# A change to a kernel

A Trainium2 kernel in raw Bass. Each change is traced through the code before it is run; then its result is given, and at the end why.

## The inputs

From the reference program:

~~~python
D_MODEL = 1024
BATCH = 1
SEQ = 512
DEPTH = 1
DEC_BATCH = 8
DEC_SEQ = 4
PAST_LEN = 1024
PAGE_SIZE = 128
NSA_HEADS = 8
NSA_KV = 2
HEAD_DIM = 64
NSA_GROUP = NSA_HEADS // NSA_KV
NSA_W = NSA_HEADS * HEAD_DIM
CMP_STRIDE = 16
CMP_LEN = 2 * CMP_STRIDE
CMP_HID = 128
SEL_BLK = 64
SEL_TOPK = 16
WINDOW = 512
Q_BLOCK = 64
ROPE_THETA = 500000.0
ROPE_DIM = HEAD_DIM // 4
HG_HEADS = 4
HG_DK = 128
HG_DV = 128
HG_W = HG_HEADS * HG_DV
HG_CHUNK = 32
MIX_W = NSA_W + HG_W
MEM_LEN = 256
CA_HEADS = 4
CA_HD = D_MODEL // CA_HEADS
FFN_HID = -(-8 * D_MODEL // (3 * 256)) * 256
IN_SIZES = [NSA_W, 3 * NSA_HEADS] + [NSA_KV * HEAD_DIM] * 6 + [HG_W] * 4
N_IN = sum(IN_SIZES)
EPS = 1e-6
FORCE_SCORE = 1e4
NEG = -1e30
kernel_name = "hymba_nsa_hgrn2_decoder_step"
~~~

The reference program's inputs, by name, type and shape:

~~~text
x_prompt: float32 [1, 512, 1024]
x_sample: float32 [8, 4, 1024]
cache_cmp_k: float32 [1, 80, 128, 2, 64]
cache_cmp_v: float32 [1, 80, 128, 2, 64]
cache_sel_k: float32 [1, 80, 128, 2, 64]
cache_sel_v: float32 [1, 80, 128, 2, 64]
cache_win_k: float32 [1, 8, 512, 2, 64]
cache_win_v: float32 [1, 8, 512, 2, 64]
state_hgrn: float32 [1, 8, 4, 128, 128]
cache_mem_k: float32 [1, 8, 256, 4, 256]
cache_mem_v: float32 [1, 8, 256, 4, 256]
page_table: int32 [8, 8]
mem_prompt: float32 [1, 256, 1024]
norm_mix: float32 [1, 1024]
w_in: float32 [1, 1024, 3352]
cmp_pe_k: float32 [1, 32, 64]
cmp_w1_k: float32 [1, 2048, 128]
cmp_w2_k: float32 [1, 128, 64]
cmp_pe_v: float32 [1, 32, 64]
cmp_w1_v: float32 [1, 2048, 128]
cmp_w2_v: float32 [1, 128, 64]
nsa_out_norm: float32 [1, 512]
hg_lb_logits: float32 [2, 512]
hg_out_norm: float32 [1, 512]
w_out: float32 [1, 1024, 1024]
norm_ca: float32 [1, 1024]
norm_mem: float32 [1, 1024]
ca_wq: float32 [1, 1024, 1024]
ca_wk: float32 [1, 1024, 1024]
ca_wv: float32 [1, 1024, 1024]
ca_wo: float32 [1, 1024, 1024]
norm_ffn: float32 [1, 1024]
ffn_w_gate: float32 [1, 1024, 2816]
ffn_w_up: float32 [1, 1024, 2816]
ffn_w_down: float32 [1, 2816, 1024]
final_norm: float32 [1024]
~~~

## The kernel

This version passes the check below. Parts that the changes do not touch are left out, as marked.

~~~python
from contextlib import ExitStack
import numpy as np
import concourse.bass as bass
from concourse import mybir
F32 = mybir.dt.float32
F32R = mybir.dt.float32r
I32 = mybir.dt.int32
ALU = mybir.AluOpType
ACT = mybir.ActivationFunctionType
AX = mybir.AxisListType.X
P = 128
DM = 1024
KT = DM // P
SEQ = 512
DB, DS = 8, 4
NSMP = DB * DS
TOK = SEQ + NSMP
HALF = TOK // 2
QT = SEQ // P
# ... lines 20 to 22 left out
NH, NG, HD = 8, 2, 64
NR = NH // NG
GW = NG * HD
# ... lines 26 to 28 left out
WIN = 512
CHID = 128
HH, HK = 4, 128
# ... lines 32 to 36 left out
NEG = -1e30
SCALE = HD ** -0.5
CSCALE = CD ** -0.5
CSEG = PAST // STR
NCB = CSEG - 1
PSEG = SEQ // STR
NPB = PSEG - 1
C_Q, C_G, C_CK, C_SK, C_WK, C_HQ, C_HF, C_HI, C_HG = 0, 512, 536, 792, 1048, 1304, 1816, 2328, 2840
# ... lines 45 to 47 left out
RAWS, XKS = 4, 4
ROWV = 88
V_MIX, V_CA, V_MEM, V_FFN, V_FIN, V_NSA, V_HG, V_LB, V_PEK, V_PEV = 0, 8, 16, 24, 32, 40, 44, 48, 56, 72
def constants():
    f = np.float32
    rows = np.arange(P)
# ... lines 54 to 82 left out
    parts["jidx"] = np.tile(np.arange(16), (P, 1))
# ... lines 84 to 90 left out
        n += v.shape[1]
        cols.append(v.astype(f))
# ... lines 93 to 98 stand in the diff
def plan():
    ring, last, chunks = [], {}, []
    splits, free, signalled = [], [], [0]
    def item(*n):
        ring.append(n)
# ... lines 104 to 106 left out
        last[n] = len(ring) - 1
# ... lines 108 to 138 left out
    for kv in range(2):
        chunk("w1", kv)
    def tiles(x):
# ... lines 142 to 156 left out
    heads = [(i, g, r) for i in range(QT) for g in range(NG) for r in range(NR)]
# ... lines 158 to 160 left out
    for n in range(len(heads)):
        if n % 8 == 0:
            item("PTc", n // 8)
# ... lines 164 to 178 stand in the diff
    item("A", 0, 0)
    item("A", 0, 1)
# ... lines 181 to 185 left out
        half(c, 1, key=(c, "s"))
# ... lines 187 to 257 left out
    item("sum", 3)
    for tt in range(QT + 1):
# ... lines 260 to 270 stand in the diff
def bc(ap, axis, n):
    ap = ap.unsqueeze(axis)
    shape = list(ap.shape)
    shape[axis] = n
    return ap.broadcast_to(shape)
def build(nc, a, out, cat):
    ring, hold, chunk_last, chunks, splits, split_free, raws, heads = plan()
    ctx = ExitStack()
    with ctx:
        sems = {}
        def sem(name):
            if name not in sems:
                sems[name] = ctx.enter_context(nc.semaphore(name))
            return sems[name]
        base = {}
        def sb(name, cols):
            base[name] = nc.sbuf_base
            return ctx.enter_context(nc.sbuf_tensor(name, [P, cols], F32))
        RING = [ctx.enter_context(nc.psum_tensor(f"ring{k}", [P, 1024], F32)) for k in range(3)]
        HOLD = ctx.enter_context(nc.psum_tensor("hold", [P, 1024], F32))
        psum_full = sem("psum_full")
        psum_free = [sem(f"psum_free{k}") for k in range(3)]
        hold_full, hold_free = sem("hold_full"), sem("hold_free")
        X = sb("x_res", KT * TOK)[:, :].rearrange("p (k t) -> p k t", k=KT)
# ... lines 295 to 297 left out
        CST = sb("cst", sum(n for _, n in cat.values()))
        GV = sb("vectors", ROWV)
        ones = sb("ones", P)
        small = sb("small", 512)
        PGID = ctx.enter_context(nc.sbuf_tensor("page_of_partition", [P, DB], I32))
        PGROW = ctx.enter_context(nc.sbuf_tensor("page_rows", [P, DB], I32))
        RSTD = sb("rstd", TOK)
        MEAN = sb("mean_square", TOK)
        def cst(name):
            at, n = cat[name]
            return CST[:, at:at + n]
        ident = cst("ident")
# ... lines 310 to 313 left out
        def take(phase, n, first=None):
            at = top.get(phase, 0) if first is None else first
            top[phase] = at + n
            assert top[phase] <= ARENA, (phase, top[phase])
            return A[:, at:at + n]
# ... lines 319 to 323 left out
        qT = take("nsa", NR * TOK).rearrange("p (r t) -> p r t", r=NR)
        qrT = take("nsa", NR * TOK).rearrange("p (r t) -> p r t", r=NR)
        kT = take("nsa", 2 * TOK).rearrange("p (s t) -> p s t", s=2)
        vtok = take("nsa", 5 * 2 * GW).rearrange("p (t s d) -> p t s d", t=5, s=2)
        qbd = take("nsa", 512).rearrange("p (k n) -> p k n", k=2)
        gates = take("nsa", 5 * 24).rearrange("p (t n) -> p t n", t=5)
        gsmp = take("nsa", 6).rearrange("p (r n) -> p r n", r=2)
# ... lines 331 to 339 stand in the diff
        vc = take("nsa", 9 * GW).rearrange("p (b n) -> p b n", b=9)
        w2 = take("nsa", 2 * HD).rearrange("p (k n) -> p k n", k=2)
        T0 = top["nsa"]
# ... lines 343 to 351 left out
        cP = take("nsa", 992)
        PTc = qT.rearrange("p r t -> p (r t)")[:, 0:2 * 1024].rearrange("p (s n) -> p s n", s=2)
# ... lines 354 to 364 stand in the diff
                      for n in (TOK // 2, TOK // 4, SEQ // 8, SEQ // 16, SEQ // 32, SEQ // 64, SEQ // 128)]
# ... lines 366 to 369 left out
        T[0] = hF
        AP_ = take("hg", HH * SEQ).rearrange("p (h t) -> p h t", h=HH)
        AS_ = take("hg", HH * NSMP).rearrange("p (h t) -> p h t", h=HH)
# ... lines 373 to 388 left out
        mkT = take("ca", 2048, lo_at + HH * TOK).rearrange("p (k n) -> p k n", k=KT)
# ... lines 390 to 396 stand in the diff
            return nc.alloc_sbuf_tensor_at(name, [P, n], F32R, offset=at)[:, :]
        HIDH, HIDL = [rounded(n, base["arena"] + 4 * FT * TOK * x, FT * TOK).rearrange("p (k t) -> p k t", k=FT)
# ... lines 399 to 408 left out
        NTS = [None, KX[:, :, 0:TOK]]
# ... lines 410 to 417 stand in the diff
        msc = small[:, 184:186]
# ... lines 419 to 423 left out
        def wsl(name):
# ... lines 425 to 432 stand in the diff
            return XKP if CGROUPS[x][1] == 2 else (XKA, XKB)[CGROUPS[x][1]]
        def cross_in(kind, b):
            x = [load[:2] for load in CLOADS].index((kind, b))
            k = CLOADS[x][2]
            return RC[k], cload[k], 16 * sum(load[2] == k for load in CLOADS[:x + 1])
# ... lines 438 to 459 stand in the diff
        BY_ROWS, KH = ("cmp", "sel", "win", "q0", "q1", "hi0", "hi1", "wk", "wv"), KT // 2
# ... lines 461 to 469 left out
        def half_of(T, x, kk=KT, cols=P):
            return T[:, x % 2, 0:kk * cols].rearrange("p (k n) -> p k n", k=kk)
        def split_slot_free(e, x):
            if x < 2:
                return
            kind, what = split_free[x - 2]
# ... lines 476 to 479 left out
        class SplitsLo:
            def __init__(self, e, ops, first):
                self.e, self.ops, self.x = e, ops, first
            def upto(self, x):
                while self.x <= x:
                    w, kk, cols, _, _ = split_view(list(splits)[self.x])
# ... lines 486 to 492 left out
        def full(e, key):
            e.wait_ge(psum_full, ring[key] + 1)
        def evac(e, key):
            e.wait_ge(psum_free[ring[key] % 3], ring[key] // 3 + 1)
        def slot(key):
            return RING[ring[key] % 3]
        def freed(key):
            return psum_free[ring[key] % 3]
        block = ctx.enter_context(nc.Block())
        @block.tensor
        def _(pe):
            mm, tr = nc.tensor.matmul, nc.tensor.transpose
            def open_item(key):
                i = ring[key]
                if i >= 3:
                    pe.wait_ge(psum_free[i % 3], i // 3)
                return RING[i % 3]
            def open_hold(key):
                if hold[key]:
                    pe.wait_ge(hold_free, hold[key])
                return HOLD
# ... lines 514 to 627 left out
                    last.then_inc(psum_full, 1)
# ... lines 629 to 635 stand in the diff
                    last = tr(ps[:, j * rows:(j + 1) * rows], raw[0:rows, j * GW:(j + 1) * GW],
# ... lines 637 to 730 left out
            def weigh(n):
# ... lines 732 to 741 left out
                for s in range(2):
                    for k in range(i + 1):
                        at = (s * (i + 1) + k) * P
                        last = mm(o[:, 1 + s], PTb[:, n % 2, at:at + P], vtok[:, k, s, g * HD:(g + 1) * HD],
# ... lines 746 to 751 stand in the diff
            for n in range(len(heads)):
# ... lines 753 to 759 left out
                    last.then_inc(psum_full, 1)
# ... lines 761 to 804 stand in the diff
                    last = tr(ps[:, j * P:(j + 1) * P], sS[:, j * P:(j + 1) * P], ident)
                last.then_inc(psum_full, 1)
                ps = open_item(("sPT", rd, 1))
# ... lines 808 to 838 stand in the diff
            SMP_AT = (0, HH * NSMP, HH * NSMP + HH * NSMP // 2)
# ... lines 840 to 991 left out
            def sample_scores(x):
                if x == 0:
                    pe.wait_ge(sem("cross_diag"), 1)
                    open_hold(("cS",))
                for u in range(2):
                    evac(pe, ("cx", x, u))
                for kk in range(2):
                    for q in range(4):
                        at = (2 * (q % 2) + kk) * MEM
                        last = mm(HOLD[32 * q:32 * q + 32, 0:MEM], qbc[:, 2 * (x % 4) + kk, 2 * q + x // 4, :],
                                  KT4[2 * (x % 2) + q // 2][:, at:at + MEM], start=(x == 0 and kk == 0),
                                  stop=(x == 7 and kk == 1))
                last.then_inc(hold_full if x == 7 else sem("cross_keys_used"), 1)
# ... lines 1005 to 1140 left out
        def p4(ps, cols=256):
            return ps[:, 0:4 * cols].rearrange("p (t n) -> p t n", t=4)
        @block.scalar
        def _(act):
            fn = nc.scalar.activation
            step = Steps(act, "act_step")
            COPY, EXP = ACT.Copy, ACT.Exp
# ... lines 1148 to 1150 left out
            def copy_out(key, out_, in_):
                full(act, key)
                fn(out_, in_, COPY).then_inc(freed(key), 1)
# ... lines 1154 to 1259 left out
                key = ("xk", kv, group_tiles(kv, g4)[j])
# ... lines 1261 to 1304 left out
            def exps(n):
                i, g, r = heads[n]
                act.wait_ge(sem("row_max"), n + 1)
                ps, L = slot(("S", n)), (i + 1) * P
                for s in range(2):
                    at = (g * NR + r) * 3 + 1 + s
                    ins = fn(Pb[:, n % 2, s * 512:s * 512 + L], ps[:, s * 512:s * 512 + L], EXP,
                             bias=snm[:, 2 * (n % 2) + s:2 * (n % 2) + s + 1], scale=SCALE,
                             accum_out=DEN[:, i, at:at + 1])
# ... lines 1314 to 1319 left out
            for n in range(len(heads)):
# ... lines 1321 to 1323 left out
                w = 2 * (i + 1) * P
# ... lines 1325 to 1350 stand in the diff
                key = ("hf", h)
                full(act, key)
                fn(two(hK[:, h, :]), halves(slot(key)), EXP, scale=-1.0).then_inc(freed(key), 1)
# ... lines 1354 to 1548 left out
        def _(dve):
# ... lines 1550 to 1661 left out
                dve.sem_inc(sem("q_diag"), 1)
# ... lines 1663 to 1719 left out
            def row_max(n):
                i = heads[n][0]
                key = ("S", n)
                full(dve, key)
                s2 = slot(key)[:, :].rearrange("p (s n) -> p s n", s=2)
                diag = s2[:, :, i * P:(i + 1) * P]
                step(tt_(diag, diag, bc(cst("causal"), 1, 2), ALU.add))
                mx = smx[:, 2 * (n % 2):2 * (n % 2) + 2]
                step(v.tensor_reduce(mx, s2[:, :, 0:(i + 1) * P], AX, ALU.max))
                if n >= 2:
                    evac(dve, ("S", n - 2))
                ts(snm[:, 2 * (n % 2):2 * (n % 2) + 2], mx, -SCALE, None, ALU.mult).then_inc(sem("row_max"), 1)
            def mix_branches(i, g):
                dve.wait_ge(hold_full, hold[("o", i, g)] + 1)
                evac(dve, ("S", i * 8 + g * 4 + 3))
                step(v.reciprocal(rc12, DEN[:, i, g * 12:(g + 1) * 12]))
                step(tt_(rc12, rc12, gates[:, i, g * 12:(g + 1) * 12], ALU.mult))
                tt_(osum.rearrange("p (n d) -> p n d", n=12), HOLD[:, 0:768].rearrange("p (n d) -> p n d", n=12),
                    bc(rc12, 2, HD), ALU.mult).then_inc(hold_free, 1)
# ... lines 1739 to 1766 stand in the diff
                                ALU.add).then_inc(freed(key), 1)
                evac(dve, key)
# ... lines 1769 to 1803 stand in the diff
                step(v.tensor_reduce(o2, acc.rearrange("p b d -> p d b"), AX, ALU.add))
                step(ts(o2[:, 0:HD], o2[:, 0:HD], cst("isg")[:, 0:1], None, ALU.mult))
# ... lines 1806 to 1811 stand in the diff
            for n, tl in ((P, slice(0, QT)), (NSMP, slice(QT, QT + 1))):
# ... lines 1813 to 1838 left out
            def total(L):
                _, _, pairs, _ = spans(L)
# ... lines 1841 to 1858 left out
            def take_scores(L):
# ... lines 1860 to 1862 left out
                acc = past(AP_.rearrange("p h t -> p (h t)"), L).rearrange("p (x k) n -> p x k n", x=HH * QT)
# ... lines 1864 to 2103 left out
            for tt in range(1, QT, 2):
                key = ("y", tt)
                full(dve, key)
                ts(ymid[:, tt, :], slot(key)[:, :], rs5[:, tt:tt + 1], None, ALU.mult).then_inc(freed(key), 1)
        @block.gpsimd
        def _(pool):
            g = nc.gpsimd
            g.memset(ss, 0.0).then_inc(sem("sums_cleared"), 1)
            g.memset(ones[:, :], 1.0).then_inc(sem("ones"), 1)
            gather_list = [k for k in raws if gathered_tile(k)]
# ... lines 2114 to 2128 stand in the diff
            g.memset(qtok[:, QT, :], 0.0).then_inc(sem("cleared"), 1)
            g.memset(ksw[:, QT, :, :].rearrange("p s d -> p (s d)"), 0.0).then_inc(sem("cleared"), 1)
            pool.wait_ge(sem("pages_in"), 16 * NPAGE)
            pool.wait_ge(sem("cst_in"), 16)
            g.tensor_scalar(PGROW[:, :], PGID[:, :], float(PROWS), cst("page_row"), ALU.mult,
                            ALU.add).then_inc(sem("page_rows"), 1)
# ... lines 2135 to 2175 left out
            pool.wait_ge(sem("cmp_rows_out"), 32)
            pool.sem_inc(sem("t_stored"), 1)
            gather(16 - (RAWS - 1))
            pool.wait_ge(hold_full, hold[("h", 1, 0)] + 1)
            g.memset(qr0[HD:P], 0.0).then_inc(sem("q_padded"), 1)
            pool.wait_ge(sem("q0_copied"), 1)
# ... lines 2182 to 2193 stand in the diff
                    pool.wait_ge(hold_full, hold[("dSs", h - 2)] + 1)
                g.tensor_tensor(Vbd[0:NSMP, h % 2, :].rearrange("p (b e) -> p b e", b=DB),
# ... lines 2196 to 2206 left out
            for n in range(2):
                for b in range(DB):
                    rows = (WIN - DS) * GW
                    src = a["cache_win_" + "kv"[n]].rearrange("l b t g d -> (l b) (t g d)")[b, DS * GW:WIN * GW]
# ... lines 2211 to 2252 left out
        def _(sp):
            def cols(name, at, n):
                return a[name][0, :, at:at + n].rearrange("(k p) n -> p k n", p=P)
            src = {("cmp",): cols("w_in", C_CK, 256), ("sel",): cols("w_in", C_SK, 256),
# ... lines 2257 to 2274 left out
            def weights(name):
                n = chunks[name]
                if n >= WRING:
                    before_ = order[n - WRING]
                    if before_ in chunk_last:
                        sp.wait_ge(psum_full, chunk_last[before_] + 1)
                    else:
                        sp.wait_ge(sem("weights_lo"), max(x for name_, x in splits.items() if name_[:-1] == before_) + 1)
                s = src[name]
# ... lines 2284 to 2303 stand in the diff
                    sp.dma_start(XST[0:NSMP, QT, :], a["x_sample"].rearrange("b t n -> (b t) n")).then_inc(
                        sem(f"x_in{QT}"), 16)
                    sp.dma_start(CST[:, 0:P], a["tables"][:, 0:P]).then_inc(sem("ident_in"), 16)
            for name, at, rows in (("norm_mix", V_MIX, 8), ("norm_ca", V_CA, 8), ("norm_mem", V_MEM, 8),
                                   ("norm_ffn", V_FFN, 8), ("nsa_out_norm", V_NSA, 4), ("hg_out_norm", V_HG, 4)):
                sp.dma_start(VECS[at:at + rows, :], a[name][0].rearrange("(k p) -> k p", p=P)).then_inc(sem("vec_in"), 16)
            sp.dma_start(VECS[V_FIN:V_FIN + 8, :], a["final_norm"].rearrange("(k p) -> k p", p=P)).then_inc(sem("vec_in"), 16)
            sp.dma_start(VECS[V_LB:V_LB + 8, :], a["hg_lb_logits"].rearrange("l (k p) -> (l k) p", p=P)).then_inc(
                sem("vec_in"), 16)
            for n in range(2):
                sp.dma_start(VECS[V_PEK + 16 * n:V_PEK + 16 * n + 16, :], a["cmp_pe_" + "kv"[n]][0].rearrange(
                    "(k t) d -> k (t d)", t=2)).then_inc(sem("vec_in"), 16)
                sp.dma_start(w2[:, n, :], a["cmp_w2_" + "kv"[n]][0]).then_inc(sem("w2_in"), 16)
            weights(order[0])
            sp.dma_start(CST[:, P:], a["tables"][:, P:]).then_inc(sem("cst_in"), 16)
            weights(order[1])
            for n in range(NPAGE):
                sp.dma_start(PGID[n * PROWS:(n + 1) * PROWS, :],
                             bc(a["page_table"][:, n], 0, PROWS),
# ... lines 2323 to 2336 stand in the diff
            sp.wait_ge(sem("smp_o"), 2)
# ... lines 2338 to 2340 left out
            sp.wait_ge(sem("smp_o_out0"), 16 * 4)
            sp.wait_ge(sem("smp_o_out1"), 16 * 4)
            sp.dma_start(otok[0:NSMP, QT, :], scr_o).then_inc(sem("smp_o_in"), 16)
# ... lines 2344 to 2405 left out
~~~

## The check

Each version is built for the chip and then run in the instruction-level simulator with its race detector on. The run must end, and the outputs must be finite and agree with the reference within bounds. A version can fail by a data race, a semaphore race, a deadlock, NaN or inf, wrong values, a read of memory that it has not written, or a refusal by the build. The simulator fills memory that was never written with NaN and refuses most reads of bytes that still belong to an earlier tile. The race detector takes semaphore waits and drains, with what follows from them, as order. Queue order serves between TensorE's matmuls and transposes, except in the row-tile case below; on another engine it does not order a compute instruction's write after an earlier compute instruction's read, whatever the distance. It also counts as data races, when nothing orders them, two engines on one PSUM bank and 32-partition quadrant, reads included; two matmuls from different row tiles of one tiling mode into one bank and quadrant; and two Pool instructions in which different Q7 cores both read or both write the same 16 partitions, the cores being counted from each operand's start partition. A wait on an engine's compute instruction covers its earlier compute instructions. Most reads of SBUF or PSUM bytes last written under another tensor's name are refused, padding included.

## Change 1, to the kernel above

~~~diff
--- before.py
+++ after.py
@@ -93,6 +93,7 @@
     return at, np.ascontiguousarray(np.concatenate(cols, 1), dtype=f)
 CLOADS = [("k", 0, 0), ("k", 2, 1), ("k", 4, 2), ("k", 6, 3), ("k", 1, 4), ("k", 3, 5), ("k", 5, 0), ("k", 7, 1),
           ("v", 0, 2), ("v", 2, 3), ("v", 4, 4), ("v", 6, 5), ("v", 1, 0), ("v", 3, 1), ("v", 5, 2), ("v", 7, 3)]
+SMS_AT, IMP_AT = 22, 27
 CGROUPS = [(0, 2), (0, 0), (0, 1), (1, 2), (1, 0), (1, 1)]
 def group_tiles(kv, g4):
     return [8] if g4 == 2 else [4 * g4 + j for j in range(4)]
@@ -164,15 +165,21 @@
         item("PT", n)
         if n + 2 < len(heads):
             item("S", n + 2)
-    for rd in range(2):
-        item("sms", rd)
-        item("imp", rd)
-        for b in range(4):
-            item("skT", rd, b)
-        for b in range(4):
-            item("wkT", rd, b)
+        for rd in range(2):
+            if n in (SMS_AT, IMP_AT):
+                item("sms" if n == SMS_AT else "imp", rd)
+    def sample_keys(rd):
+        item("wkT", rd, 0)
+        item("wkT", rd, 1)
+        item("Sw", rd)
         item("sPT", rd, 0)
         item("sPT", rd, 1)
+    for b in range(4):
+        item("skT", 0, b)
+    sample_keys(0)
+    for b in range(4):
+        item("skT", 1, b)
+    sample_keys(1)
     for c in ("hf", "hq"):
         for n in range(2):
             by_feature(c, n)
@@ -260,11 +267,10 @@
         item("y", tt)
     hold = [("h",) + x for x in CGROUPS] + [("o", i, g) for i in range(QT) for g in range(NG)]
     for rd in range(2):
-        hold += [("Ss", rd), ("Sw", rd), ("PV", rd)]
+        hold += [("Ss", rd), ("PV", rd)]
     hold += [("As",)] + [("dSs", h) for h in range(HH)] + [("cS",), ("cO",)]
     raws = [("c", kv, n) for kv, g4 in CGROUPS for n in group_tiles(kv, g4)]
-    for rd in range(2):
-        raws += [(k, rd, b) for k in ("sk", "wk", "sv", "wv") for b in range(4)]
+    raws += [(k, rd, b) for rd in range(2) for k in ("sk", "sv") for b in range(4)]
     return ({n: i for i, n in enumerate(ring)}, {n: i for i, n in enumerate(hold)}, last,
             {n: i for i, n in enumerate(chunks)}, {n: i for i, n in enumerate(splits)}, free,
             {n: i for i, n in enumerate(raws)}, heads)
@@ -331,9 +337,8 @@
         DEN = take("nsa", 4 * 24).rearrange("p (i n) -> p i n", i=4)
         RAW = take("nsa", RAWS * 1024).rearrange("p (s n) -> p s n", s=RAWS)
         XKA = take("nsa", XKS * 1024)
-        XK = XKA.rearrange("p (s n) -> p s n", s=XKS)
-        HX = take("nsa", 2 * 504).rearrange("p (s n) -> p s n", s=2)
-        HT = take("nsa", 504)
+        HXA = take("nsa", 3 * 504)
+        HX, HT = HXA[:, 0:1008].rearrange("p (s n) -> p s n", s=2), HXA[:, 1008:1512]
         qr0 = XKA[:, 0:NR * SEQ].rearrange("p (r t) -> p r t", r=NR)
         gateT = XKA[:, 0:TOK]
         kcT = take("nsa", 9 * NCB).rearrange("p (b n) -> p b n", b=9)
@@ -354,11 +359,15 @@
         osum = take("nsa", 768)
         sS = take("nsa", 1056, T0)
         wS = take("nsa", 544)
-        cS = take("nsa", 64)
-        cPn = take("nsa", 64)
         sPT = take("nsa", 1024)
         mPT = take("nsa", 896)
         oacc = take("nsa", 384 + 128 + 64)
+        XK = [XKA[:, 0:1024], XKA[:, 1024:2048]] + [take("nsa", 1024, T0 + 4096 + x * 1024) for x in range(2)]
+        cS, cPn = [[take("nsa", 64) for _ in range(2)] for _ in range(2)]
+        norm_rows = nc.alloc_sbuf_tensor_at("norm_rows", [P, 1024], F32, offset=base["rstd"])[:, :]
+        KV = [RAW[:, x, :] for x in range(RAWS)] + [XKA[:, 2048:3072], XKA[:, 3072:4096],
+                                                    HXA[:, 0:1024], norm_rows]
+        WKV = [x.rearrange("p r t -> p (r t)")[:, 512 * b:512 * (b + 1)] for x in (qT, qrT) for b in range(4)]
         kltok = A[:, 0:HH * 640].rearrange("p (h c n) -> p h c n", h=HH, c=5)
         hi = take("hg", 5 * 512).rearrange("p (t n) -> p t n", t=5)
         T = [None] + [take("hg", HH * n).rearrange("p (h n) -> p h n", h=HH)
@@ -390,7 +399,6 @@
         mv = take("ca", 2048).rearrange("p (m n) -> p m n", m=2)
         qbc = take("ca", 2048).rearrange("p (k b n) -> p k b n", k=KT, b=DB)
         KX = take("ca", 2048).rearrange("p (s n) -> p s n", s=2)
-        norm_rows = nc.alloc_sbuf_tensor_at("norm_rows", [P, 1024], F32, offset=base["rstd"])[:, :]
         KT4 = [KX[:, 0, :], KX[:, 1, :], mst_all[:, 768:1792], norm_rows]
         crow = QC.rearrange("p k t -> p (k t)")[:, 0:DM]
         def rounded(name, at, n):
@@ -410,8 +418,11 @@
         cb, smx, snm = small[:, 0:2], small[:, 2:6], small[:, 6:10]
         pmx = small[:, 16:48]
         rc12 = small[:, 48:60]
-        smx1, snm1, sden, coef = small[:, 60:64], small[:, 64:68], small[:, 68:72], small[:, 72:76]
-        imp, drop, eqj, mn = small[:, 80:96], small[:, 96:112], small[:, 112:128], small[:, 128:130]
+        smx1, snm1, sden, coef = [[small[:, 384 + 16 * rd + x:388 + 16 * rd + x] for rd in range(2)]
+                                  for x in (0, 4, 8, 12)]
+        imp, eqj, mn = small[:, 80:96], small[:, 112:128], small[:, 128:130]
+        drop = [small[:, 416 + 16 * rd:432 + 16 * rd] for rd in range(2)]
+        fresh = [small[:, 256 + 64 * rd:320 + 64 * rd] for rd in range(2)]
         ss, rs5, sm5, t5 = small[:, 130:135], small[:, 136:141], small[:, 192:197], small[:, 198:203]
         lb, lbn, lb1 = small[:, 144:148], small[:, 148:152], small[:, 152:156]
         xmx, xnm, xden = small[:, 160:168], small[:, 168:176], small[:, 176:184]
@@ -425,8 +436,9 @@
             n = chunks[name]
             return W[:, n % WRING, :], wload[n % WRING], 16 * (n // WRING + 1)
         wload = [sem(f"weights_in{k}") for k in range(WRING)]
-        rgather = [sem(f"raw_gathered{k}") for k in range(RAWS)]
+        rgather = [sem(f"raw_gathered{k}") for k in range(2 * RAWS)]
         rload = [sem(f"raw_in{k}") for k in range(RAWS)]
+        wkv_in = [sem(f"window_in{k}") for k in range(2 * RAWS)]
         cload = [sem(f"cross_in{k}") for k in range(6)]
         sload = [sem(f"state_in{k}") for k in range(HH)]
         def block_rows(x):
@@ -438,22 +450,24 @@
         def group_bank(x):
             return HOLD[:, x % 2 * 512:x % 2 * 512 + 512]
         def gathered_tile(name):
-            return (name[0] == "c" and name[2] < 8) or name[0] in ("sk", "sv")
+            return name[0] != "c" or name[2] < 8
+        def raw_slot(name):
+            return raws[name] % RAWS if name[0] == "c" else name[2] + (RAWS if name[0] == "sv" else 0)
         def raw_count(name):
-            n = raws[name]
-            lst = list(raws)
-            c = sum(gathered_tile(lst[m]) == gathered_tile(name) for m in range(n % RAWS, n + 1, RAWS))
-            return (rgather if gathered_tile(name) else rload)[n % RAWS], 16 * c
-        def raw_free(e, n):
-            if n < RAWS:
-                return
-            k = list(raws)[n - RAWS]
-            if k[0] == "c":
-                full(e, ("xk", k[1], k[2]))
-            elif k[0] in ("sk", "wk"):
-                full(e, (k[0] + "T", k[1], k[2]))
+            same = [x for x in raws if raw_slot(x) == raw_slot(name) and gathered_tile(x) == gathered_tile(name)]
+            return (rgather if gathered_tile(name) else rload)[raw_slot(name)], 16 * (same.index(name) + 1)
+        def raw_free(e, name):
+            kind, rd, b = name
+            if kind == "c" or (kind, rd) == ("sk", 0):
+                earlier = [x for x in list(raws)[:raws[name]] if raw_slot(x) == raw_slot(name)]
+                if earlier:
+                    full(e, ("xk",) + earlier[-1][1:])
+            elif kind == "sk":
+                full(e, ("skT", 0, b))
+            elif rd == 0:
+                full(e, ("kvc", 1, 1))
             else:
-                e.wait_ge(sem("values_used"), 8 * k[1] + (4 if k[0] == "wv" else 0) + k[2] + 1)
+                e.wait_ge(sem("values_used"), 1)
         def past(ap, L):
             w = 2 * LEVELS[L]
             return ap.rearrange("p (k w) -> p k w", w=w)[:, :, w // 2:w] if L else ap
@@ -629,7 +643,7 @@
             def cmp_transpose(kv, n):
                 s, c = raw_count(("c", kv, n))
                 pe.wait_ge(s, c)
-                raw = RAW[:, raws[("c", kv, n)] % RAWS, :]
+                raw = RAW[:, raw_slot(("c", kv, n)), :]
                 rows = P if n < 8 else SEQ // 8
                 ps = open_item(("xk", kv, n))
                 for j in range(8):
@@ -746,6 +760,23 @@
                                   start=(k == 0), stop=(k == i))
                 if r == NR - 1:
                     last.then_inc(hold_full, 1)
+            def sample_compressed(rd):
+                if rd == 0:
+                    pe.wait_ge(sem("q_diag"), 2)
+                    evac(pe, ("kvc", 0, 0))
+                    evac(pe, ("kvc", 0, 1))
+                qd = [qbd[:, k, rd * P:(rd + 1) * P] for k in range(2)]
+                ps = open_item(("sms", rd))
+                for b in range(4):
+                    mm(ps[32 * b:32 * b + 32, 0:NCB], qd[0][:, 32 * b:32 * b + 32], kcT[:, 4 * rd + b, :],
+                       start=True, stop=True)
+                for s in range(2):
+                    last = mm(ps[:, 64 + 32 * s:96 + 32 * s], qd[1], kT[:, s, SEQ:TOK], start=True, stop=True)
+                last.then_inc(psum_full, 1)
+            def sample_importance(rd):
+                ps = open_item(("imp", rd))
+                pe.wait_ge(sem("smp_cmp"), rd + 1)
+                mm(ps[:, 0:64], cst("gsum"), cPn[rd], start=True, stop=True).then_inc(psum_full, 1)
             score(0)
             cmp_out(1, 1)
             score(1)
@@ -761,44 +792,46 @@
                 probs_t(n)
                 if n + 2 < len(heads):
                     score(n + 2)
+                if n in (SMS_AT, IMP_AT):
+                    for rd in range(2):
+                        sample_compressed(rd) if n == SMS_AT else sample_importance(rd)
                 if n:
                     weigh(n - 1)
             weigh(len(heads) - 1)
-            def raw_keys_t(kind, rd, b, tiles):
-                s, c = raw_count((kind, rd, b))
+            def selected_keys_t(rd, b):
+                s, c = raw_count(("sk", rd, b))
                 pe.wait_ge(s, c)
-                ps = open_item((kind + "T", rd, b))
-                for j in range(tiles):
-                    last = tr(ps[:, j * P:(j + 1) * P], RAW[:, raws[(kind, rd, b)] % RAWS, j * P:(j + 1) * P], ident)
+                ps = open_item(("skT", rd, b))
+                for j in range(8):
+                    last = tr(ps[:, j * P:(j + 1) * P], KV[b][:, j * P:(j + 1) * P], ident)
                 last.then_inc(psum_full, 1)
-            pe.wait_ge(sem("q_diag"), 2)
-            evac(pe, ("kvc", 0, 0))
-            evac(pe, ("kvc", 0, 1))
-            for rd in range(2):
-                qd = [qbd[:, k, rd * P:(rd + 1) * P] for k in range(2)]
-                ps = open_item(("sms", rd))
+            def window_keys_t(rd, p):
+                ps = open_item(("wkT", rd, p))
+                for x in range(2):
+                    b = 2 * p + x
+                    pe.wait_ge(wkv_in[b], 16 * (rd + 1))
+                    for j in range(4):
+                        last = tr(ps[:, (4 * x + j) * P:(4 * x + j + 1) * P], WKV[b][:, j * P:(j + 1) * P], ident)
+                last.then_inc(psum_full, 1)
+            def selected_scores(rd):
+                open_hold(("Ss", rd))
                 for b in range(4):
-                    mm(ps[32 * b:32 * b + 32, 0:NCB], qd[0][:, 32 * b:32 * b + 32], kcT[:, 4 * rd + b, :],
-                       start=True, stop=True)
-                for s in range(2):
-                    last = mm(ps[:, 64 + 32 * s:96 + 32 * s], qd[1], kT[:, s, SEQ:TOK], start=True, stop=True)
+                    evac(pe, ("skT", rd, b))
+                for c in range(2):
+                    for b in range(4):
+                        rows = slice(32 * b, 32 * b + 32)
+                        last = mm(HOLD[rows, c * 512:(c + 1) * 512], qbd[:, 1, rd * P + 32 * b:rd * P + 32 * b + 32],
+                                  XK[b][:, c * 512:(c + 1) * 512], start=True, stop=True)
+                last.then_inc(hold_full, 1)
+            def window_scores(rd):
+                ps = open_item(("Sw", rd))
+                for p in range(2):
+                    evac(pe, ("wkT", rd, p))
+                for b in range(4):
+                    last = mm(ps[32 * b:32 * b + 32, 0:512], qbd[:, 1, rd * P + 32 * b:rd * P + 32 * b + 32],
+                              XK[b // 2][:, b % 2 * 512:b % 2 * 512 + 512], start=True, stop=True)
                 last.then_inc(psum_full, 1)
-                ps = open_item(("imp", rd))
-                pe.wait_ge(sem("smp_cmp"), rd + 1)
-                mm(ps[:, 0:64], cst("gsum"), cPn, start=True, stop=True).then_inc(psum_full, 1)
-                for kind, tiles, hk in (("sk", 8, "Ss"), ("wk", 4, "Sw")):
-                    for b in range(5):
-                        if b < 4:
-                            raw_keys_t(kind, rd, b, tiles)
-                        if b == 1:
-                            open_hold((hk, rd))
-                        if b:
-                            evac(pe, (kind + "T", rd, b - 1))
-                            for c in range(tiles // 4):
-                                last = mm(HOLD[32 * (b - 1):32 * b, c * 512:(c + 1) * 512],
-                                          qd[1][:, 32 * (b - 1):32 * b], XK[:, (b - 1) % XKS, c * 512:(c + 1) * 512],
-                                          start=True, stop=True)
-                    last.then_inc(hold_full, 1)
+            def sample_probs_t(rd):
                 ps = open_item(("sPT", rd, 0))
                 pe.wait_ge(sem("smp_sel"), rd + 1)
                 for j in range(8):
@@ -808,31 +841,61 @@
                 pe.wait_ge(sem("smp_win"), rd + 1)
                 tr(ps[0:32, 0:P], sS[:, 1024:1056], ident)
                 tr(ps[0:32, P:2 * P], wS[:, 512:544], ident)
-                tr(ps[0:NCB, 2 * P:3 * P], cPn[:, 0:NCB], ident)
+                tr(ps[0:NCB, 2 * P:3 * P], cPn[rd][:, 0:NCB], ident)
                 for j in range(4):
                     last = tr(ps[:, (3 + j) * P:(4 + j) * P], wS[:, j * P:(j + 1) * P], ident)
                 last.then_inc(psum_full, 1)
+            def sample_out(b, br):
+                return HOLD[32 * b:32 * b + 32, br * P:(br + 1) * P]
+            def fresh_values(br):
+                for b in range(4):
+                    mm(sample_out(b, br), mPT[0:32, (br - 1) * P + 32 * b:(br - 1) * P + 32 * b + 32],
+                       vtok[0:32, QT, br - 1, :], start=True, stop=False)
+            def selected_values(rd):
                 evac(pe, ("sPT", rd, 0))
                 evac(pe, ("sPT", rd, 1))
                 open_hold(("PV", rd))
-                for br, kind, tiles in ((1, "sv", 8), (2, "wv", 4)):
+                fresh_values(1)
+                for b in range(4):
+                    s, c = raw_count(("sv", rd, b))
+                    pe.wait_ge(s, c)
+                for j in range(8):
                     for b in range(4):
-                        s, c = raw_count((kind, rd, b))
-                        pe.wait_ge(s, c)
-                        o = HOLD[32 * b:32 * b + 32, br * P:(br + 1) * P]
-                        rows = slice(32 * b, 32 * b + 32)
-                        pt = sPT if br == 1 else mPT[:, 384:896]
-                        mm(o, mPT[0:32, (br - 1) * P + 32 * b:(br - 1) * P + 32 * b + 32], vtok[0:32, QT, br - 1, :],
-                           start=True, stop=False)
-                        for j in range(tiles):
-                            last = mm(o, pt[:, j * P + 32 * b:j * P + 32 * b + 32],
-                                      RAW[:, raws[(kind, rd, b)] % RAWS, j * P:(j + 1) * P],
-                                      start=False, stop=(j == tiles - 1))
-                        last.then_inc(sem("values_used"), 1)
+                        last = mm(sample_out(b, 1), sPT[:, j * P + 32 * b:j * P + 32 * b + 32],
+                                  KV[RAWS + b][:, j * P:(j + 1) * P], start=False, stop=(j == 7))
+                last.then_inc(sem("values_used"), 1)
+            def window_values(rd):
                 for b in range(4):
-                    last = mm(HOLD[32 * b:32 * b + 32, 0:P], mPT[0:NCB, 2 * P + 32 * b:2 * P + 32 * b + 32],
-                              vc[0:NCB, 4 * rd + b, :], start=True, stop=True)
+                    mm(sample_out(b, 0), mPT[0:NCB, 2 * P + 32 * b:2 * P + 32 * b + 32], vc[0:NCB, 4 * rd + b, :],
+                       start=True, stop=True)
+                fresh_values(2)
+                for b in range(4):
+                    pe.wait_ge(wkv_in[RAWS + b], 16 * (rd + 1))
+                for j in range(4):
+                    for b in range(4):
+                        last = mm(sample_out(b, 2), mPT[:, 384 + j * P + 32 * b:384 + j * P + 32 * b + 32],
+                                  WKV[RAWS + b][:, j * P:(j + 1) * P], start=False, stop=(j == 3))
                 last.then_inc(hold_full, 1)
+            for b in range(4):
+                selected_keys_t(0, b)
+            window_keys_t(0, 0)
+            selected_scores(0)
+            window_keys_t(0, 1)
+            window_scores(0)
+            sample_probs_t(0)
+            selected_keys_t(1, 0)
+            selected_values(0)
+            selected_keys_t(1, 1)
+            window_values(0)
+            selected_keys_t(1, 2)
+            selected_keys_t(1, 3)
+            window_keys_t(1, 0)
+            selected_scores(1)
+            window_keys_t(1, 1)
+            window_scores(1)
+            sample_probs_t(1)
+            selected_values(1)
+            window_values(1)
             for c in ("hf", "hq"):
                 for n in range(2):
                     feature_major(c, n)
@@ -1325,26 +1388,41 @@
                 copy_out(("PT", n), PTb[:, n % 2, 0:w], slot(("PT", n))[:, 0:w])
                 if n + 2 < len(heads):
                     exps(n + 2)
-            for rd in range(2):
-                act.wait_ge(sem("smp_cmp_in"), rd + 1)
-                fn(cPn[:, 0:NCB], cS[:, 0:NCB], EXP, bias=snm1[:, 0:1], scale=SCALE,
-                   accum_out=sden[:, 0:1]).then_inc(sem("smp_cmp_exp"), 1)
-                for kind, w in (("sk", 1024), ("wk", 512)):
-                    for b in range(4):
-                        key = (kind + "T", rd, b)
-                        copy_out(key, XK[:, b % XKS, 0:w], slot(key)[:, 0:w])
+                if n == SMS_AT:
+                    for rd in range(2):
+                        act.wait_ge(sem("smp_cmp_in"), rd + 1)
+                        fn(cPn[rd][:, 0:NCB], cS[rd][:, 0:NCB], EXP, bias=snm1[rd][:, 0:1], scale=SCALE,
+                           accum_out=sden[rd][:, 0:1]).then_inc(sem("smp_cmp_exp"), 1)
+            def sample_exps(rd):
                 act.wait_ge(sem("smp_sel_in"), rd + 1)
-                fn(sS, sS, EXP, bias=snm1[:, 1:2], scale=SCALE,
-                   accum_out=sden[:, 1:2]).then_inc(sem("smp_sel"), 1)
+                fn(sS, sS, EXP, bias=snm1[rd][:, 1:2], scale=SCALE,
+                   accum_out=sden[rd][:, 1:2]).then_inc(sem("smp_sel"), 1)
                 act.wait_ge(sem("smp_win_in"), rd + 1)
-                fn(wS, wS, EXP, bias=snm1[:, 2:3], scale=SCALE,
-                   accum_out=sden[:, 2:3]).then_inc(sem("smp_win"), 1)
+                fn(wS, wS, EXP, bias=snm1[rd][:, 2:3], scale=SCALE,
+                   accum_out=sden[rd][:, 2:3]).then_inc(sem("smp_win"), 1)
+            def sample_probs(rd):
                 copy_out(("sPT", rd, 0), sPT, slot(("sPT", rd, 0))[:, :])
                 key = ("sPT", rd, 1)
                 full(act, key)
                 step(fn(mPT[0:32, 0:2 * P], slot(key)[0:32, 0:2 * P], COPY))
                 step(fn(mPT[0:NCB, 2 * P:3 * P], slot(key)[0:NCB, 2 * P:3 * P], COPY))
                 fn(mPT[:, 384:896], slot(key)[:, 384:896], COPY).then_inc(freed(key), 1)
+            def keys_in(kind, rd, x):
+                if kind == "skT" and rd:
+                    act.wait_ge(psum_full, ring[("Sw", 0)] + 1)
+                elif kind == "wkT":
+                    act.wait_ge(hold_full, hold[("Ss", rd)] + 1)
+                copy_out((kind, rd, x), XK[x], slot((kind, rd, x))[:, :])
+            keys_in("skT", 0, 0)
+            keys_in("skT", 0, 1)
+            keys_in("wkT", 0, 0)
+            sample_exps(0)
+            sample_probs(0)
+            keys_in("skT", 1, 0)
+            keys_in("skT", 1, 1)
+            keys_in("wkT", 1, 0)
+            sample_exps(1)
+            sample_probs(1)
             split_to(splits[("hf", 1, 0)])
             act.wait_ge(sem("smp_o"), 2)
             def forget(h):
@@ -1739,28 +1817,22 @@
                 dve.wait_ge(hold_free, hold[("o", i, g)] + 1)
                 step(v.tensor_reduce(otok[:, i, g * 256:(g + 1) * 256].rearrange("p (r d) -> p r d", r=NR),
                                      osum.rearrange("p (r b d) -> p r d b", r=NR, b=3), AX, ALU.add))
-            row_max(0)
-            row_max(1)
-            for n in range(len(heads)):
-                if n + 2 < len(heads):
-                    row_max(n + 2)
-                if n and n % 4 == 0:
-                    mix_branches((n - 1) // 8, (n - 1) // 4 % 2)
-            mix_branches(QT - 1, 1)
-            for rd in range(2):
+            def sample_max(rd):
                 key = ("sms", rd)
                 full(dve, key)
                 ps = slot(key)
-                step(cp(cS[:, 0:NCB], ps[:, 0:NCB]))
-                if rd == 0:
-                    step(v.memset(cPn, 0.0))
-                step(tt_(sS[:, 1024:1056], ps[:, 64:96], cst(f"snew{rd}"), ALU.add))
-                tt_(wS[:, 512:544], ps[:, 96:128], cst(f"snew{rd}"), ALU.add).then_inc(freed(key), 1)
-                step(v.tensor_reduce(smx1[:, 0:1], cS[:, 0:NCB], AX, ALU.max))
-                ts(snm1[:, 0:1], smx1[:, 0:1], -SCALE, None, ALU.mult).then_inc(sem("smp_cmp_in"), 1)
+                step(cp(cS[rd][:, 0:NCB], ps[:, 0:NCB]))
+                step(v.memset(cPn[rd], 0.0))
+                tt_(fresh[rd].rearrange("p (s n) -> p s n", s=2), ps[:, 64:128].rearrange("p (s n) -> p s n", s=2),
+                    bc(cst(f"snew{rd}"), 1, 2), ALU.add).then_inc(freed(key), 1)
+                evac(dve, key)
+                step(v.tensor_reduce(smx1[rd][:, 0:1], cS[rd][:, 0:NCB], AX, ALU.max))
+                ts(snm1[rd][:, 0:1], smx1[rd][:, 0:1], -SCALE, None, ALU.mult).then_inc(sem("smp_cmp_in"), 1)
+            def sample_scaled(rd):
                 dve.wait_ge(sem("smp_cmp_exp"), rd + 1)
-                step(v.reciprocal(coef[:, 0:1], sden[:, 0:1]))
-                ts(cPn, cPn, coef[:, 0:1], None, ALU.mult).then_inc(sem("smp_cmp"), 1)
+                step(v.reciprocal(coef[rd][:, 0:1], sden[rd][:, 0:1]))
+                ts(cPn[rd], cPn[rd], coef[rd][:, 0:1], None, ALU.mult).then_inc(sem("smp_cmp"), 1)
+            def sample_dropped(rd):
                 key = ("imp", rd)
                 full(dve, key)
                 v.tensor_reduce(imp, slot(key)[:, 0:64].rearrange("p (j c) -> p j c", c=4), AX,
@@ -1769,35 +1841,65 @@
                 step(v.tensor_reduce(mn[:, 0:1], imp[:, 1:15], AX, ALU.min))
                 step(stt(eqj[:, 0:14], imp[:, 1:15], mn[:, 0:1], cst("jidx")[:, 1:15], ALU.is_le, ALU.mult))
                 step(v.tensor_reduce(mn[:, 1:2], eqj[:, 0:14], AX, ALU.max))
-                step(ts(drop, cst("jidx"), mn[:, 1:2], NEG, ALU.is_equal, ALU.mult))
+                step(ts(drop[rd], cst("jidx"), mn[:, 1:2], NEG, ALU.is_equal, ALU.mult))
+            row_max(0)
+            row_max(1)
+            for n in range(len(heads)):
+                if n + 2 < len(heads):
+                    row_max(n + 2)
+                if n and n % 4 == 0:
+                    mix_branches((n - 1) // 8, (n - 1) // 4 % 2)
+                for rd in range(2):
+                    if n == SMS_AT:
+                        sample_max(rd)
+                    elif n == SMS_AT + 2:
+                        sample_scaled(rd)
+                    elif n == IMP_AT:
+                        sample_dropped(rd)
+            mix_branches(QT - 1, 1)
+            def keys_in(kind, rd, x):
+                key = (kind, rd, x)
+                full(dve, key)
+                if kind == "skT" and rd:
+                    dve.wait_ge(psum_full, ring[("Sw", 0)] + 1)
+                elif kind == "wkT":
+                    dve.wait_ge(hold_full, hold[("Ss", rd)] + 1)
+                cp(XK[x], slot(key)[:, :]).then_inc(freed(key), 1)
+            def sample_scores(rd):
+                step(cp(sS[:, 1024:1056], fresh[rd][:, 0:32]))
+                step(cp(wS[:, 512:544], fresh[rd][:, 32:64]))
                 dve.wait_ge(hold_full, hold[("Ss", rd)] + 1)
                 for q in range(2):
                     ins = tt_(sS[:, q * 512:(q + 1) * 512].rearrange("p (j k e) -> p j k e", j=4, k=16),
                               HOLD[:, q * 512:(q + 1) * 512].rearrange("p (j k e) -> p j k e", j=4, k=16),
-                              bc(drop, 2, 8).unsqueeze(1).broadcast_to([P, 4, 16, 8]), ALU.add)
+                              bc(drop[rd], 2, 8).unsqueeze(1).broadcast_to([P, 4, 16, 8]), ALU.add)
                     if q:
                         ins.then_inc(hold_free, 1)
                         dve.wait_ge(hold_free, hold[("Ss", rd)] + 1)
                     else:
                         step(ins)
-                step(v.tensor_reduce(smx1[:, 1:2], sS, AX, ALU.max))
-                ts(snm1[:, 1:2], smx1[:, 1:2], -SCALE, None, ALU.mult).then_inc(sem("smp_sel_in"), 1)
-                dve.wait_ge(hold_full, hold[("Sw", rd)] + 1)
-                cp(wS[:, 0:512], HOLD[:, 0:512]).then_inc(hold_free, 1)
-                dve.wait_ge(hold_free, hold[("Sw", rd)] + 1)
+                step(v.tensor_reduce(smx1[rd][:, 1:2], sS, AX, ALU.max))
+                ts(snm1[rd][:, 1:2], smx1[rd][:, 1:2], -SCALE, None, ALU.mult).then_inc(sem("smp_sel_in"), 1)
+                keys_in("wkT", rd, 1)
+                key = ("Sw", rd)
+                full(dve, key)
+                cp(wS[:, 0:512], slot(key)[:, 0:512]).then_inc(freed(key), 1)
+                evac(dve, key)
                 w0 = wS[:, 0:512].rearrange("p (j n) -> p j n", j=4)[:, :, 0]
                 step(tt_(w0, w0, cst("swin"), ALU.add))
-                step(v.tensor_reduce(smx1[:, 2:3], wS, AX, ALU.max))
-                ts(snm1[:, 2:3], smx1[:, 2:3], -SCALE, None, ALU.mult).then_inc(sem("smp_win_in"), 1)
+                step(v.tensor_reduce(smx1[rd][:, 2:3], wS, AX, ALU.max))
+                ts(snm1[rd][:, 2:3], smx1[rd][:, 2:3], -SCALE, None, ALU.mult).then_inc(sem("smp_win_in"), 1)
+            def sample_mixed(rd):
+                c = coef[rd]
                 dve.wait_ge(sem("smp_sel"), rd + 1)
                 dve.wait_ge(sem("smp_win"), rd + 1)
                 dve.wait_ge(sem("gsmp_in"), 16 * 8)
-                step(v.reciprocal(coef[:, 1:3], sden[:, 1:3]))
-                step(tt_(coef[:, 1:3], coef[:, 1:3], gsmp[:, rd, 1:3], ALU.mult))
-                step(cp(coef[:, 0:1], gsmp[:, rd, 0:1]))
+                step(v.reciprocal(c[:, 1:3], sden[rd][:, 1:3]))
+                step(tt_(c[:, 1:3], c[:, 1:3], gsmp[:, rd, 1:3], ALU.mult))
+                step(cp(c[:, 0:1], gsmp[:, rd, 0:1]))
                 dve.wait_ge(hold_full, hold[("PV", rd)] + 1)
                 acc = oacc[:, 0:384].rearrange("p (b d) -> p b d", b=3)
-                tt_(acc, HOLD[:, 0:384].rearrange("p (b d) -> p b d", b=3), bc(coef[:, 0:3], 2, P),
+                tt_(acc, HOLD[:, 0:384].rearrange("p (b d) -> p b d", b=3), bc(c[:, 0:3], 2, P),
                     ALU.mult).then_inc(hold_free, 1)
                 dve.wait_ge(hold_free, hold[("PV", rd)] + 1)
                 o2, o3 = oacc[:, 384:512], oacc[:, 512:576]
@@ -1806,6 +1908,14 @@
                 if rd:
                     dve.wait_ge(sem("smp_o_out0"), 16 * 4)
                 stt(o3, o2[:, HD:P], cst("isg")[:, 1:2], o2[:, 0:HD], ALU.mult, ALU.add).then_inc(sem("smp_o"), 1)
+            keys_in("skT", 0, 2)
+            keys_in("skT", 0, 3)
+            sample_scores(0)
+            sample_mixed(0)
+            keys_in("skT", 1, 2)
+            keys_in("skT", 1, 3)
+            sample_scores(1)
+            sample_mixed(1)
             dve.wait_ge(sem("smp_o_in"), 16)
             dve.sem_inc(sem("otok_done"), 1)
             dve.wait_ge(sem("nsa_squares"), 1)
@@ -2114,15 +2224,14 @@
             gathered = [0]
             def gather(count):
                 for name in gather_list[gathered[0]:gathered[0] + count]:
-                    n = raws[name]
-                    raw_free(pool, n)
+                    raw_free(pool, name)
                     if name[0] == "c":
                         src, b = a["cache_cmp_" + "kv"[name[1]]], name[2]
                     else:
                         src, b = a["cache_sel_" + name[0][1]], 4 * name[1] + name[2]
-                    g.indirect_dma_start(RAW[:, n % RAWS, :], None, src.rearrange(
+                    g.indirect_dma_start(KV[raw_slot(name)], None, src.rearrange(
                         "l n (r t) g d -> (l n r) (t g d)", r=PROWS), bass.IndirectOffsetOnAxis(
-                            PGROW[:, b:b + 1], axis=0)).then_inc(rgather[n % RAWS], 16)
+                            PGROW[:, b:b + 1], axis=0)).then_inc(raw_count(name)[0], 16)
                 gathered[0] += count
             full(pool, ("xn", KT - 1))
             g.memset(qbd.rearrange("p k n -> p (k n)"), 0.0).then_inc(sem("cleared"), 1)
@@ -2182,12 +2291,11 @@
             g.memset(qrT[0:HD, :, 0:SEQ], 0.0).then_inc(sem("q_padded"), 1)
             lo = SplitsLo(pool, g, DVE_SPLITS + 1)
             lo.upto(splits[("hf", 0, 1)])
-            gather(12)
+            gather(16)
             pool.wait_ge(sem("smp_o"), 1)
             for b in range(4):
                 g.dma_start(scr_o[DS * b:DS * b + DS, :].rearrange("t (h d) -> h t d", h=NH),
                             oacc[32 * b:32 * b + 32, 512:576]).then_inc(sem("smp_o_out0"), 16)
-            gather(4)
             lo.upto(splits[("hg", 0, 0)])
             def values_diag(h):
                 if h >= 2:
@@ -2284,20 +2392,15 @@
                 kk, w = s.shape[1], s.shape[2]
                 dst, loaded, _ = wsl(name)
                 sp.dma_start(dst[:, 0:kk * w].rearrange("p (k n) -> p k n", k=kk), s).then_inc(loaded, 16)
-            def raw_tile(name):
-                n = raws[name]
-                slot_, s = RAW[:, n % RAWS, :], rload[n % RAWS]
-                kind = name[0]
-                if kind == "c" and name[2] == 8:
-                    raw_free(sp, n)
-                    sp.wait_ge(sem("cmp_rows_out"), 32)
-                    sp.dma_start(slot_[0:SEQ // 8, :], out["p_cmp_" + "kv"[name[1]]].rearrange(
-                        "l b (p t) g d -> (l b p) (t g d)", t=8)).then_inc(s, 16)
-                elif kind in ("wk", "wv"):
-                    raw_free(sp, n)
-                    b = 4 * name[1] + name[2]
-                    sp.dma_start(slot_[:, 0:512], a["cache_win_" + kind[1]][0, b].rearrange(
-                        "(p t) g d -> p (t g d)", t=4)).then_inc(s, 16)
+            def prompt_rows(kv):
+                name = ("c", kv, 8)
+                raw_free(sp, name)
+                sp.wait_ge(sem("cmp_rows_out"), 32)
+                sp.dma_start(RAW[0:SEQ // 8, raw_slot(name), :], out["p_cmp_" + "kv"[kv]].rearrange(
+                    "l b (p t) g d -> (l b p) (t g d)", t=8)).then_inc(raw_count(name)[0], 16)
+            def window_rows(kv, rd, b):
+                sp.dma_start(WKV[RAWS * kv + b], a["cache_win_" + "kv"[kv]][0, 4 * rd + b].rearrange(
+                    "(p t) g d -> p (t g d)", t=4)).then_inc(wkv_in[RAWS * kv + b], 16)
             for tt in range(QT):
                 sp.dma_start(XST[:, tt, :], a["x_prompt"][0, tt * P:(tt + 1) * P, :]).then_inc(sem(f"x_in{tt}"), 16)
                 if tt == 0:
@@ -2323,14 +2426,21 @@
                              allow_slow_non_contiguous=True).then_inc(sem("pages_in"), 16)
             for c in order[2:8]:
                 weights(c)
-            raw_tile(("c", 0, 8))
-            raw_tile(("c", 1, 8))
+            prompt_rows(0)
+            prompt_rows(1)
             weights(("hf", 0))
             weights(("hf", 1))
             weights(("hq", 0))
-            for name in raws:
-                if name[0] != "c":
-                    raw_tile(name)
+            sp.wait_ge(hold_full, hold[("o", QT - 1, 1)] + 1)
+            for kv in range(2):
+                for b in range(4):
+                    window_rows(kv, 0, b)
+            for b in range(4):
+                full(sp, ("wkT", 0, b // 2))
+                window_rows(0, 1, b)
+            sp.wait_ge(hold_full, hold[("PV", 0)] + 1)
+            for b in range(4):
+                window_rows(1, 1, b)
             def state(h):
                 sp.dma_start(S0[:, h, :].rearrange("p (b e) -> p b e", b=DB),
                              a["state_hgrn"][0, :, h].rearrange("b d e -> d b e")).then_inc(sload[h], 16)
~~~

### Trace

1. Hunks in order.
 - `plan`: `sms`/`imp` items move into the heads loop (n = 22, 27). `wkT` has two items per round and `Sw` becomes a ring item. `hold` loses `Sw`, and `raws` loses `wk`, `wv`.
 - Buffers: `HXA`, `XK` as four tiles, doubled `cS`/`cPn`, `norm_rows` moved up, `KV` and `WKV` views.
 - `small`: per-round `smx1..coef` (384 to 415), `drop` (416 to 447), `fresh` (256 to 383).
 - Semaphores: `rgather` 8, `wkv_in` 8; new `raw_slot`, `raw_count`, `raw_free`.
 - TensorE, ScalarE and VectorE: the sample code is split into helpers and reordered.
 - Pool: `gather(16)`. SP: `prompt_rows`, `window_rows`.

2. Ring order. At n=22 the plan gives PT22, S24, sms0, sms1; TensorE runs `probs_t(22)`, `score(24)`, then both `sample_compressed`. At n=27 it is PT27, S29, imp0, imp1 on both sides. The tail is skT00..03, wkT00, wkT01, Sw0, sPT00, sPT01, skT10..13, wkT10, wkT11, Sw1, sPT10, sPT11. The calls open the same sequence; `selected_values(0)` and `window_values(0)` open only HOLD. Orders agree.

3. Can the moved items deadlock the loop? sms0 reuses S23's slot, freed by `exps(23)`. sms1 reuses PT22's, which ScalarE copies before waiting for `smp_cmp_in`. S25 reuses sms0's, which VectorE frees in `sample_max(0)` right after `row_max(24)`. ScalarE then waits `smp_cmp_in` 1 and 2, both from VectorE at n=22. `sample_scaled` at VectorE n=24 gives `smp_cmp` 1 and 2, and TensorE needs them at n=27. VectorE's n=24 `mix_branches` needs `weigh(23)`, issued at TensorE n=24, before that wait. imp0 and imp1 are read at VectorE n=27 after `row_max(29)`. PT28 needs S29, freed by `exps(29)` on ScalarE at n=27. No cycle.

4. Tail progress. ScalarE takes skT00, skT01, wkT00; VectorE takes skT02, skT03. wkT00 opens after skT01 is freed. `selected_scores(0)` needs all four copies, then signals Ss0, which releases ScalarE's wkT00 copy and VectorE's scores. VectorE copies wkT01, TensorE makes Sw0, VectorE signals `smp_win_in`. sPT00 opens on wkT00's slot and waits `smp_sel`; sPT01 waits `smp_win`; skT10 opens on Sw0's slot, freed by VectorE. skT13 needs skT10 freed, which ScalarE does after `sample_probs(0)`. `selected_scores(1)` needs VectorE's skT12/13, after `sample_mixed(0)`, which needs PV0, issued earlier. Round 1 repeats this, so it moves.

5. HOLD counts: Ss and PV each give one `hold_full` (the final matmul of `selected_scores`, and of `window_values`) and one `hold_free`. `selected_values` raises only `values_used`. The indices fit the shortened list.

6. Is an accumulation cleared? `fresh_values(1)` starts each quadrant; eight j steps with `start=False` finish columns 128:256. Branch 0's `start=True` comes after that; by the Trainium skill's PSUM page it clears bits over the bank and quadrant, not data. Branch 0 is complete when `fresh_values(2)` clears again, and branch 2 then accumulates over j = 0..3. Between b values the quadrant differs. K=32 and K=63 operands both start at row 0, so no two different row tiles of a mode meet.

7. Gathers. The list's last 16 are sk0, sv0, sk1, sv1. sk0 waits for the slot's last `xk` transpose; `earlier[-1]` is a "c" name, since each sk0 has its own slot. sk1 waits `full(skT,0,b)`. sv0 waits `kvc(1,1)`. sv1 waits `values_used` ≥ 1; the second increment needs sv1 itself, so only the first can meet it. Each `rgather` slot increments for a next tile only after the earlier one was consumed. Pool sends `smp_o_out0` after `gather(16)`; sv1 needs only `selected_values(0)`, so VectorE's round-1 wait for it resolves.

8. Overlays of `KV`. Slots 4 and 5 are `XKA[:,2048:4096]`; `qr0` is exactly columns 0:2048 (4·512), so they are disjoint. Slot 6 is 1024 of 1512 columns of `HXA`; its last reader is the MLP output `kvc(1,1)`. Slot 7 is `norm_rows`, 1024 columns over `RSTD` and `MEAN` (1088), written and read under its own name. Late readers of `RSTD` between `kvc(1,1)` and the sample end are not printed; the printed hf evacuation uses no RSTD.

9. `WKV` is 2048 of 2176 columns in `qT` and `qrT`. SP waits for `o(3,1)`, the last `weigh`, so TensorE's reads of qT, qrT and `PTc` are past; qbd was built before `q_diag`, which TensorE waited for at n=22. Reloads: keys after `wkT(0,b//2)`, values after PV0. Does the next phase overwrite early? `kltok` covers A 0:2560. ScalarE waits `smp_o` ≥ 2 before `forget`, SP waits it after defining `state`, and VectorE waits `smp_o_in`; all follow PV1.

10. `XK` hazards. `wkT` copies wait for Ss of the round, so the sk reads are over; XK[1] passes from ScalarE to VectorE through TensorE's evac and that wait. `skT` of round 1 waits for Sw0. XK[0..1] over `qr0` follows `psum_full` of skT, after every score.

11. Temporaries. sS to oacc sum to 1056+544+1024+896+576 = 4096, exactly where XK[2] begins; XK[3] ends at T0+6144, and `cS`/`cPn` at T0+6400. These last are written during the loop. Loop users that can be counted: Pb 2048, PTb 2048, cP 992, osum 768, in all 5856, below 6144. Lines 343 to 351 and ARENA are left out.

12. VectorE write after read. `sample_scores(1)` writes sS and wS first: PV0's wait covers TensorE's transposes, and the two reduces were stepped. `o2` in round 1 is rewritten after stepped copies that cover round 0's last `stt`. `coef[rd][:,0:1]` is rewritten after `imp` was seen, which depends on `smp_cmp`. `imp`, `mn` and `eqj` are shared but every reader is stepped. `fresh` preserves the sms columns until sS is free of Pb.

13. Legality: `fresh` has one PSUM input and fp32 SBUF output. Each `Sw` output is 512 columns, one bank. Twelve semaphores are added; the total is not printed.

14. Forecast: nothing printed fails. The riskiest new access is the SP load into `qT`/`qrT`, closed by `sp.wait_ge(hold_full, hold[("o", QT - 1, 1)] + 1)`. What remains is unseen: the tenants of T0+6144 during the loop, the arena limit, and late `RSTD` readers.

Verdict before the run: it passes the check (chance of passing: 80 in 100).

### Result

The version passed the check. It also gave the right result on a Trainium2 chip.

## Why change 1 passed

A near version deadlocked:

~~~text
DeadlockException: Deadlock detected!
simulate(): machine quiescent with 54 timeline(s) still parked — deadlock:
  core 0 I-11024: parked on SemWait { wait: SyncWait { sync_type: semaphore, id: 100, ant_name: Some("psum_full"), wait_mode: sem_ge_imm, wait_value: Some(132), wait_reg: None }, receive_overhead_ns: 7 }
  core 0 I-12446: parked on SemWait { wait: SyncWait { sync_type: semaphore, id: 100, ant_name: Some("psum_full"), wait_mode: sem_ge_imm, wait_value: Some(137), wait_reg: None }, receive_overhead_ns: 8 }
[cut]
~~~

From that version to this one:

~~~diff
--- before.py
+++ after.py
@@ -1855,5 +1855,5 @@
                     elif n == SMS_AT + 2:
                         sample_scaled(rd)
-                    elif n == IMP_AT + 1:
+                    elif n == IMP_AT:
                         sample_dropped(rd)
             mix_branches(QT - 1, 1)
~~~

The easiest place to break is the three-slot PSUM ring inside the heads loop. From n = 27 TensorE opens PT27, S29, imp0, imp1, PT28, S30. `open_item` makes item i wait for item i-3 to be freed, so S30 reuses imp0's slot. Only VectorE frees it, in `sample_dropped(0)`.

The line `elif n == IMP_AT:` runs `sample_dropped` at VectorE's n = 27, after `row_max(29)` and before `row_max(30)`. S29 precedes imp0 in the ring, and imp0's matmul waits for `smp_cmp`, which VectorE raised at n = 24. Both imp tiles can therefore be produced and freed.

The near version placed it at `IMP_AT + 1`. At n = 28 VectorE first runs `row_max(30)`, which waits for S30 on `psum_full`. TensorE cannot open S30, because imp0 is freed only later in VectorE's own program. The message names no engines. Likely the wait for 132 is VectorE on S30: five items later comes skT00, whose wait is 137, the one Pool makes in `raw_free` before gathering sk1. The rule is the code's own `psum_free` protocol together with each engine's program order.

The trace in hindsight. The forecast was right. Step 3 decided it: it placed "imp0 and imp1 are read at VectorE n=27 after row_max(29)" and found no cycle. It spelled out the reuse for S25 over sms0, and for PT28 over S29, but not S30 over imp0, the edge on which the near version hung. Steps 8 and 11 left open late readers of `RSTD`, the tenants of T0+6144 during the loop and the arena limit, and step 13 left the semaphore total; all rested on left-out lines. The pass settles these for the checker, and the chip run gave the right result.

To carry over. When items are inserted into a shared three-slot PSUM ring, check for each that its consumer frees the slot before that same engine waits for the item three places later or any item after it.
